# A change to a kernel

A Trainium2 kernel in raw Bass. Each change is traced through the code before it is run; then its result is given, and at the end why.

## The inputs

From the reference program:

~~~python
D_MODEL = 1024
BATCH = 1
SEQ = 256
DEPTH = 1
DEC_BATCH = 8
DEC_SEQ = 1
PAST_LEN = 256
PAGE_SIZE = 128
H_A = 4
DK_A = 128
DV_A = 128
W_A = H_A * DV_A
HGRN_CHUNK = 64
H_B = 4
DK_B = 64
DV_B = 2 * DK_B
QK_B = H_B * 2 * DK_B
W_B = H_B * DV_B
Q_BLOCK = 128
NEG_INF = -1e30
N_EXPERTS = 32
TOP_K = 4
D_FF = D_MODEL
SWIGLU_LIMIT = 7.0
SWIGLU_ALPHA = 1.702
MOE_BLOCK = 128
EPS = 1e-6
IN_SPLITS = (W_A, 2 * W_A, 3 * W_A, 4 * W_A, 4 * W_A + QK_B, 4 * W_A + 2 * QK_B,
             4 * W_A + 2 * QK_B + W_B, 4 * W_A + 2 * QK_B + W_B + D_MODEL)
D_IN = 4 * W_A + 2 * QK_B + W_B + 2 * D_MODEL
kernel_name = 'hgrn2_diffattn_moe_decoder_step'
~~~

The reference program's inputs, by name, type and shape:

~~~text
x_prompt: float32 [1, 256, 1024]
x_sample: float32 [8, 1, 1024]
cache_k: float32 [1, 20, 128, 4, 128]
cache_v: float32 [1, 20, 128, 4, 128]
state_hgrn: float32 [1, 8, 4, 128, 128]
page_table: int32 [8, 2]
c_prompt: float32 [1, 1024]
c_sample: float32 [8, 1024]
w_mod: float32 [1, 1024, 6144]
b_mod: float32 [1, 6144]
g_pre_mix: float32 [1, 1024]
g_post_mix: float32 [1, 1024]
g_pre_ffn: float32 [1, 1024]
g_post_ffn: float32 [1, 1024]
w_in: float32 [1, 1024, 5632]
hgrn_lb: float32 [2, 512]
g_hgrn: float32 [1, 4, 128]
lam_q1: float32 [1, 64]
lam_k1: float32 [1, 64]
lam_q2: float32 [1, 64]
lam_k2: float32 [1, 64]
g_subln: float32 [1, 128]
w_proj_a: float32 [1, 512, 1024]
w_proj_b: float32 [1, 512, 1024]
w_out: float32 [1, 1024, 1024]
w_router: float32 [1, 1024, 32]
b_router: float32 [1, 32]
w_gate_up: float32 [1, 32, 1024, 2048]
b_gate_up: float32 [1, 32, 2048]
w_down: float32 [1, 32, 1024, 1024]
b_down: float32 [1, 32, 1024]
~~~

## The kernel

This version passes the check below. Parts that the changes do not touch are left out, as marked.

~~~python
import math
from contextlib import ExitStack
import numpy as np
import concourse.bass as bass
from concourse import mybir
F32 = mybir.dt.float32
BF16 = mybir.dt.bfloat16
I32 = mybir.dt.int32
U32 = mybir.dt.uint32
ALU = mybir.AluOpType
ACT = mybir.ActivationFunctionType
AX = mybir.AxisListType.X
P = 128
D = 1024
KC = D // P
TP = 256
NS = 8
T = TP + NS
# ... lines 19 to 21 left out
W = H * DV
CHUNK = 64
NHC = TP // CHUNK
# ... lines 25 to 27 left out
E = 32
TOPK = 4
M = 32
MAXB = E + T * TOPK // M + 1
LIMIT = 7.0
ALPHA = 1.702
SIG_MAX = 1.0 / (1.0 + math.exp(-ALPHA * LIMIT))
EPS = 1e-6
LAM_INIT = 0.2
NEG = -1e30
SLOT = 2048
UNIT = 4096
# ... lines 40 to 45 stand in the diff
                ("sbias", PAST + 1), ("pair", 32), ("selt", NS), ("maps", 2), ("lamc", 2)]
CONST = {}
_at = 0
for _n, _w in CONST_WIDTHS:
    CONST[_n] = (_at, _w)
    _at += _w
NCONST = _at
def constants():
# ... lines 54 to 71 left out
    put("scan", np.tile((np.arange(T) % CHUNK != 0) & (np.arange(T) < TP), (P, 1)))
# ... lines 73 to 91 left out
for _i, _u in enumerate(IN_ORDER):
# ... lines 93 to 98 left out
UNIT_AT = {u: n for n, u in enumerate(UNITS)}
# ... lines 100 to 106 left out
AUX = {n: i for i, n in enumerate(AUX_ORDER)}
PROJ_ORDER = [n for u in IN_ORDER for n in IN_NAMES[u]]
PROJ = {n: i for i, n in enumerate(PROJ_ORDER)}
NPROJ = len(PROJ_ORDER)
def build(nc, a, o):
    ctx = ExitStack()
    with ctx:
        def sb(name, shape, dt=F32):
            return ctx.enter_context(nc.sbuf_tensor(name, shape, dt))
        sems = {}
        def S(name):
            if name not in sems:
                sems[name] = ctx.enter_context(nc.semaphore(name))
            return sems[name]
        big = sb("big", [P, (NSLOT - 1) * UNIT])
        late = big[:, 0:8 * SLOT]
        ring = big[:, 8 * SLOT:12 * SLOT]
        low = {}
        at = 12 * SLOT
        for n, w in (("x", NCH * D), ("gates", 2 * KC * T), ("agT", H * T), ("va", 2 * W), ("vb", 2 * W), ("vas", W),
                     ("vbs", W), ("lamv", 256), ("cT", KC * 32), ("vrows", P), ("VTs", 72), ("VT", P)):
            low[n] = big[:, at:at + w]
            at += w
        assert at <= 9 * UNIT, at
# ... lines 131 to 140 left out
        cst = sb("cst", [P, NCONST])
        wide = sb("wide", [P, NCH * D])
        hTG = sb("hTG", [P, KC * T + 2 * D])
        hT = hTG[:, 0:KC * T].rearrange("p (k t) -> p k t", k=KC)
        mod = sb("mod", [P, 3, 512])
        gpost = sb("gpost", [P, 512])
        gpre = sb("gpre", [64, 512])
        G = hTG[:, KC * T:KC * T + 2 * D].rearrange("p (s n) -> p s n", s=2)
        att_even = sb("att", [P, 2, 384])
        tok = sb("tok", [P, W])
        biases = sb("biases", [96, 2 * D], BF16)
        sel = sb("sel", [96, E], BF16)
        zeros = sb("zeros", [96, P], BF16)
        small = sb("small", [P, 672])
        A1 = sb("A1", [P, KC, 9])
# ... lines 156 to 162 stand in the diff
        q_rows = nc.dram_tensor("q_rows", (NS, W), F32, kind="Internal").ap()
        g_rows = nc.dram_tensor("g_rows", (4, 9, D), F32, kind="Internal").ap()
        PB = [ctx.enter_context(nc.psum_tensor(f"PB{i}", [P, 512], F32)) for i in range(8)]
        def C(name, rows=P):
            at, w = CONST[name]
            return cst[0:rows, at:at + w]
# ... lines 169 to 171 left out
        AQ, FG, LN, GC, KK, KD, ET, OA, OB = (
# ... lines 173 to 190 left out
        eps = sb("eps", [P, 1])
# ... lines 192 to 204 left out
        Gf = hTG[:, KC * T:KC * T + 2 * D]
# ... lines 206 to 211 left out
        bias_f = gates[0:E, 0:3 * D]
        bias_t = gates[0:E, 3 * D:4 * D]
        wr = sb("wr", [P, KC, E])
        wrA = C("scan")[:, 0:KC * E].rearrange("p (k e) -> p k e", k=KC)
        br = sb("br", [P, E])
# ... lines 217 to 230 left out
        for n, w in (("ssq", 3), ("rs", 3), ("lb", 12), ("omlb", 4), ("lam", 8), ("egl", 16), ("nm", 16),
                     ("l", 16), ("r", 16), ("snm", 1), ("sl", 1), ("sr", 1), ("top", 24), ("idx", 24),
                     ("idf", 24), ("ge", 12), ("gs", 3), ("gr", 3), ("g", 12), ("grel", 12),
                     ("nb", 32), ("incl", 32), ("cmp", 32), ("first", NCH), ("y2", 6), ("vaT", 32), ("vbT", 32),
# ... lines 235 to 238 left out
        def sv(n, lo=0, hi=None, rows=P, r0=0):
            s, w = sm[n]
            return small[r0:rows, s + lo:s + (w if hi is None else hi)]
        mo = {}
# ... lines 243 to 245 left out
        mo["glu"], mo["lin"], mo["sig"] = (modf[0:64, i * 512:(i + 1) * 512] for i in range(3))
        act_rows = modf[:, 2 * 512:2 * 512 + 256]
        mo["y"] = tok[:, :]
        mo["y_part"] = cst[:, CONST["scan"][0] - 64:CONST["scan"][0] + 448]
        mo["eq"] = attf[:, 0:NCH * TOPK * M]
        mo["Pm"] = attf[:, 384:384 + NCH * M]
        mo["PgT"] = attf[:, 480:480 + T]
        b_down = [modf[:, 0:512], gpost[:, :]]
        gate_T = wr[:, :, :].rearrange("p k e -> p (k e)")[:, 0:NCH * E]
        mo["xT"] = cst[:, dead:dead + 256]
        mo["actT"] = cst[:, dead + 256:dead + 512]
# ... lines 257 to 260 left out
        place = mo["Pm"].rearrange("p (c e) -> p c e", c=NCH)
        ytile = cst[:, dead:dead + D]
        mo["eqG"] = cst[:, dead + 1088:dead + 1472]
        mo["Pg"] = cst[:, dead + 512:dead + 608]
        x1_last = modf[:, 0:D]
        squares = cst[:, dead:dead + 512]
        ffn_scale = [(0, 768, attf), (768, D, C("sbias")[:, 0:256])]
        ffn_shift = [(0, 512, tok[:, :]), (512, D, gpost[:, :])]
        ffn_scale_s = [(0, D, modf[0:NS, 0:D])]
        ffn_shift_s = [(0, 512, modf[0:NS, 1024:1536]), (512, D, gpre[0:NS, :])]
        def x1_of(c):
            return x1_last if c == 1 else x[:, c, :]
# ... lines 273 to 278 stand in the diff
        def acc(c, half):
            return acc_of[c, half][:, :]
        def unit_slot(n):
            if n % NSLOT == NSLOT - 1:
                return hTG[:, 0:UNIT]
            return big[:, (n % NSLOT) * UNIT:(n % NSLOT + 1) * UNIT]
        def unit_landed(n):
            return S(f"w{n % NSLOT}_landed"), 16 * (n // NSLOT + 1)
# ... lines 287 to 305 left out
        def _(sp):
            wmod = a["w_mod"][0].rearrange("(k p) n -> p k n", p=P)
            win = a["w_in"][0].rearrange("(k p) n -> p k n", p=P)
            def load_unit(n):
                e, u = n // NU, n % NU
                if u < 4:
                    src = a["w_gate_up"][0, e, u * 2 * P:(u + 1) * 2 * P, :].rearrange("(p r) n -> p (r n)", r=2)
                else:
                    src = a["w_down"][0, e, (u - 4) * 4 * P:(u - 3) * 4 * P, :].rearrange("(p r) n -> p (r n)", r=4)
                sp.dma_start(unit_slot(n), src).then_inc(unit_landed(n)[0], 16)
            def load_pa():
                w = a["w_proj_a"][0].rearrange("(h p) n -> p h n", p=P)
                sp.wait_ge(S("self_ready"), 1)
                sp.wait_ge(S("pd_ready"), H)
                sp.dma_start(pa_tile[0], w[:, :, 0:512]).then_inc(S("pa0_landed"), 16)
                sp.wait_ge(S("ms_ready"), 1)
                sp.dma_start(pa_tile[1], w[:, :, 512:1024]).then_inc(S("pa1_landed"), 16)
            for dst, src in ((vrows[VC:VC + 8, :], a["c_prompt"].rearrange("a (k p) -> (a k) p", p=P)),
                             (vrows[VC + 8:VC + 72, :], a["c_sample"].rearrange("a (k p) -> (a k) p", p=P)),
                             (ident, a["consts"][:, 0:P])):
                sp.dma_start(dst, src).then_inc(S("small_loaded"), 16)
            sp.dma_start(x[:, 0:2, :], a["x_prompt"][0].rearrange("(c p) d -> p c d", p=P)).then_inc(S("x_loaded"), 16)
            for n, u in enumerate(UNITS):
                if n >= 4:
                    sem, value = after_unit(n - 4)
                    sp.wait_ge(S(sem), value)
# ... lines 332 to 334 left out
                if u[0] == "mod":
                    src = wmod[:, u[2], u[1] * 2048:(u[1] + 1) * 2048]
                elif u[0] == "in":
                    src = win[:, :, u[1] * 512 + u[2] * 256:u[1] * 512 + (u[2] + 1) * 256]
                    dst = dst.rearrange("p (k n) -> p k n", k=KC)
                elif u[0] == "pb":
                    w = a["w_proj_b"][0].rearrange("(h p) n -> p h n", p=P)
                    src = w[:, :, u[1] * 512:(u[1] + 1) * 512]
                    dst = dst.rearrange("p (h n) -> p h n", h=H)
                else:
                    src = a["w_out"][0, u[1] * 256:(u[1] + 1) * 256, :].rearrange("(k p) n -> p k n", p=P)
                    dst = dst.rearrange("p (k n) -> p k n", k=2)
                sp.dma_start(dst, src).then_inc(S(f"piece{n % 4}_landed"), 16)
                if u == ("wo", 1):
                    sp.wait_ge(S("s0_ready"), H)
                    load_unit(0)
                    sp.wait_ge(S("out_stored"), 32)
                    sp.wait_ge(S("oa_gated"), 1)
                    load_unit(8)
            sp.wait_ge(S("merge_full"), 2 * KC)
            sp.wait_ge(S("st_stored"), 16)
            for h in range(2):
                sp.wait_ge(S(f"s0_{h}_stored"), 32)
            for n in range(1, 4):
                load_unit(n)
            sp.wait_ge(S("merge_free"), 2 * KC)
            load_unit(7)
            sp.wait_ge(S("wo_half_used"), 1)
            load_unit(4)
            sp.wait_ge(S("yo_full"), 4)
            load_unit(5)
            sp.wait_ge(S("x_spilled"), 32)
            sp.wait_ge(S("x1_half"), 2 * NCH)
            sp.wait_ge(S("aux_full"), AUX["xa1"] + 1)
            load_unit(6)
            sp.wait_ge(S("aux_full"), AUX["rt1"] + 1)
            load_unit(9)
            sp.wait_ge(S("tab_ready"), 1)
            for n in range(NSLOT, NLOAD):
                e, u = (n - NSLOT) // NU, (n - NSLOT) % NU
# ... lines 375 to 381 stand in the diff
            sp.dma_start(g2r[:, 0, :], bass.AP(g_rows.tensor, 9 * D, [[0, P], [1, D]])).then_inc(S("g2_loaded"), 16)
            for j in range(4):
                cols = slice(j * 256, (j + 1) * 256)
# ... lines 385 to 391 stand in the diff
        @block.gpsimd
        def _(pool):
            pool.dma_start(pgt[0:1, :], a["page_table"].rearrange("(a b) n -> a (b n)", a=1)).then_inc(S("pg_loaded"), 16)
            pool.memset(mod[:, :, :], 0.0).then_inc(S("zeroed"), 1)
            pool.wait_ge(S("zeroed"), 1)
            for j in range(4):
                src = bass.AP(a["b_mod"].tensor, j * 512, [[0, 9], [2048, 3], [1, 512]])
                pool.dma_start(mod[32 * j:32 * j + 9, :, :], src).then_inc(S("bmod_loaded"), 16)
            pool.wait_ge(S("hT_ready"), KC)
            for i, n in enumerate(("lam_q1", "lam_k1", "lam_q2", "lam_k2")):
                pool.dma_start(lamv[:, i, :], bass.AP(a[n].tensor, 0, [[0, P], [1, 64]])).then_inc(S("lam_loaded"), 16)
            pool.dma_start(bias_f[:, 0:2 * D], a["b_gate_up"][0]).then_inc(S("bias_loaded"), 16)
            for j in range(4):
                g = a["g_post_mix"] if j < 2 else a["g_post_ffn"]
                src = bass.AP(g.tensor, (j % 2) * 512, [[0, 32], [1, 512]])
                pool.dma_start(gpost[32 * j:32 * j + 32, :], src).then_inc(S("gpost_loaded"), 16)
            for j in range(2):
                src = bass.AP(a["g_pre_ffn"].tensor, j * 512, [[0, 32], [1, 512]])
                pool.dma_start(gpre[32 * j:32 * j + 32, :], src).then_inc(S("gpost_loaded"), 16)
# ... lines 411 to 415 left out
            def pages(b, dst, cache, sem):
                for g in range(NPG):
                    page = pool.value_load(pgt[0:1, b * NPG + g:b * NPG + g + 1], min_val=0,
                                           max_val=a["cache_k"].shape[1] - 1)
                    src = a[cache][0, bass.ds(page, 1), :, :, :].rearrange("a p h n -> p (a h n)")
                    pool.dma_start(dst[:, b % 2, g, :], src).then_inc(S(f"{sem}{b % 2}_loaded"), 16)
# ... lines 422 to 426 left out
            for b in range(NS):
# ... lines 428 to 430 left out
                src = bass.AP(q_rows.tensor, b * W, [[0, P], [1, W]])
                pool.dma_start(q_all[:, b, :], src).then_inc(S(f"k{b % 2}_loaded"), 16)
# ... lines 433 to 452 left out
            for which, (g, first) in enumerate(((1, 0), (2, 2), (1, 2), (2, 0))):
# ... lines 454 to 459 left out
            pool.dma_start(G[:, 0, :], bass.AP(g_rows.tensor, 0, [[0, P], [1, D]])).then_inc(S("g1_loaded"), 16)
# ... lines 461 to 466 left out
            for which, parts in ((2, ffn_shift), (3, ffn_scale)):
                for lo, hi, dst in parts:
                    pool.dma_start(dst, bass.AP(g_rows.tensor, which * 9 * D + lo, [[0, P], [1, hi - lo]])
                                   ).then_inc(S("ffn_loaded"), 16)
            pool.wait_ge(S("x1_ready"), 1)
            pool.dma_start(x_spill[TP:T, :], x[0:NS, 2, :]).then_inc(S("x_spilled"), 16)
# ... lines 473 to 475 left out
            pool.dma_start(x_spill[P:TP, :], x1_last).then_inc(S("last_spilled"), 16)
# ... lines 477 to 480 left out
                pool.tensor_tensor(xn[:, 1, lo:hi], xn[:, 1, lo:hi], row, ALU.add).then_inc(S("h2_ready"), 1)
            pool.wait_ge(S("h2_ready"), NCH + 2)
            pool.wait_ge(S("aux_full"), AUX["xb1"] + 1)
            pool.wait_ge(S("last_spilled"), 16)
            for j in range(4):
# ... lines 486 to 494 stand in the diff
                if AUX[name] >= 3:
                    pe.wait_ge(S("aux_free"), AUX[name] - 2)
                return aux(name)
            def full(mm):
                mm.then_inc(S("aux_full"), 1)
            def unit(*key):
                n = UNIT_AT[key]
                pe.wait_ge(S(f"piece{n % 4}_landed"), 16 * (n // 4 + 1))
# ... lines 503 to 519 left out
            def mods_after(u, half):
                for _ in range(MODS_AFTER[2 * IN_ORDER.index(u) + half]):
# ... lines 522 to 533 left out
            def in_T(u, *between):
                for j, name in enumerate(IN_NAMES[u]):
# ... lines 536 to 548 left out
            def in_tok(u, *between):
                names = IN_NAMES[u]
                banks = [proj_bank(n) for n in names]
                for half in range(2):
                    w = unit("in", u, half)
                    for c in range(2):
                        for k in range(KC):
                            mm = pe.matmul(banks[c][:, half * 256:(half + 1) * 256], hT[:, k, c * P:(c + 1) * P],
                                           w[:, k * 256:(k + 1) * 256], start=(k == 0), stop=(k == KC - 1))
                        if half:
                            mm.then_inc(S("proj_full"), 1)
                        for step in between[3 * half + c]:
                            step[0](*step[1:])
                    for k in range(KC):
                        j = k % 4
                        mm = pe.matmul(banks[2][32 * j:32 * j + 32, half * 256:(half + 1) * 256], hT[:, k, T - 32:T],
                                       w[:, k * 256:(k + 1) * 256], start=(k < 4), stop=(k >= 4))
                    mm.then_inc(S("proj_full" if half else "tok_half"), 1)
                    mods_after(u, half)
                    for step in between[3 * half + 2]:
# ... lines 569 to 611 left out
            def rows_from(name, src, cols, n):
                bank = begin(name)
                pe.wait_ge(S("proj_free"), PROJ["bq3" if src is QT else "bk3"] + 1)
# ... lines 615 to 745 left out
            def branch(name, src, first):
                for s in range(KC):
# ... lines 748 to 751 left out
                    else:
                        pe.wait_ge(S(f"pa{s // 4}_landed"), 16)
# ... lines 754 to 819 left out
            for c in range(2):
                for half in range(2):
                    zero(acc(c, half), 512)
# ... lines 823 to 833 left out
            def down_biases():
                pe.wait_ge(S("bdown_loaded"), 16 * 8)
                pe.wait_ge(S("gate_T_ready"), 1)
                for c in range(2):
                    for half in range(2):
                        for j in range(4):
                            rows = slice(32 * j, 32 * j + 32)
                            pe.matmul(acc(c, half)[rows, :], gate_T[rows, c * E:(c + 1) * E], b_down[half][rows, :],
                                      start=False, stop=False, tile_position=(32 * j, 32 * j))
                for j in range(4):
                    rows = slice(32 * j, 32 * j + 32)
                    pe.matmul(ACC2[rows, 0:256], gate_T[rows, 2 * E:3 * E],
                              b_down[j // 2][rows, (j % 2) * 256:(j % 2 + 1) * 256],
                              start=False, stop=False, tile_position=(32 * j, 32 * j))
            def groups(row):
                return row.rearrange("p (t u h j c) -> p t j h u c", t=2, u=2, h=2, j=2)
            def gather():
                for c in range(NCH):
                    for j in range(4):
                        by_row = xn[:, c, :].rearrange("t (u g i r) -> t g u r i", u=4, g=4, r=2)[:, j]
                        mm = pe.matmul(MISC[32 * j:32 * j + 32, 0:256], mo["Pm"][:, c * M:(c + 1) * M],
                                       by_row, start=(c == 0), stop=(c == NCH - 1))
                mm.then_inc(S("gathered"), 1)
            def scatter_prompt(last, chunks=(0, 1)):
                for c in chunks:
                    for half in range(2):
                        rows = slice(64 * half + 32 * c, 64 * half + 32 * c + 32)
                        mm = pe.matmul(acc(c, half), mo["PgT"][rows, c * P:(c + 1) * P], mo["y"][rows, :],
                                       start=False, stop=last, tile_position=(64 * half + 32 * c, 0))
                return mm
            def scatter_samples(last):
                for j in range(4):
                    rows = slice(32 * j, 32 * j + 32)
                    mm = pe.matmul(ACC2[32 * j:32 * j + NS, 0:256], mo["PgT"][rows, TP:T],
                                   mo["y"][rows, (j % 2) * 256:(j % 2 + 1) * 256], start=False, stop=last,
                                   tile_position=(32 * j, 32 * j))
                mm.then_inc(S("scattered"), 1)
            def gates_T():
                for c in range(NCH):
                    n = rows_of[c]
                    for j in range(4):
                        mm = pe.matmul(GU[32 * j:32 * j + 32, c * P:c * P + n], mo["Pg"][0:n, c * M:(c + 1) * M],
                                       ident[0:n, 0:n], start=True, stop=True, tile_position=(0, 32 * j))
                mm.then_inc(S("gates_turned"), 1)
            def gate_up(e, b):
# ... lines 879 to 883 left out
                    for u in range(4):
                        pe.wait_ge(*unit_landed(e * NU + u))
                        w = unit_slot(e * NU + u)
                        for r in range(2):
                            for j in range(4):
                                mm = pe.matmul(GU[32 * j:32 * j + 32, :], mo["xT"][:, (2 * u + r) * M:(2 * u + r + 1) * M],
                                               groups(w[:, r * 2 * D:(r + 1) * 2 * D])[:, j // 2, j % 2],
                                               start=False, stop=(u == 3 and r == 1))
                        mm.then_inc(S("w_used"), 1)
            def rest(e, b):
                    pe.wait_ge(S("P_ready"), b + 2)
                    pe.wait_ge(S("y_ready"), b + 1)
                    gather()
                    scatter_prompt(False)
                    scatter_samples(False)
                    pe.wait_ge(S("pg_ready"), b + 1)
                    pe.wait_ge(S("gu_free"), b + 1)
                    pe.wait_ge(S("sig_ready"), b + 1)
# ... lines 902 to 910 stand in the diff
                                               w[:, r * D + half * 512:r * D + (half + 1) * 512],
                                               start=(u == 0 and r < 2), stop=(u == 1 and r >= 2))
                        mm.then_inc(S("w_used"), 1)
            pe.wait_ge(S("P_ready"), 1)
            pe.wait_ge(S("h2_ready"), NCH + 2)
            gather()
            pe.wait_ge(S("aux_free"), AUX["rt1"] + 1)
            zero(ACC2, 256)
# ... lines 919 to 922 left out
            for e in range(E):
                if e == 2:
                    down_biases()
                if e == 0:
                    with pe.Fori(0, blocks_of_first) as b:
                        gate_up(e, b)
                        pe.wait_ge(S("tab_ready"), 1)
                        pe.reg_load(blocks_of_first, tab[0:1, 1:2])
                        rest(e, b)
                    continue
                first = pe.value_load(tab[0:1, e:e + 1], min_val=0, max_val=MAXB)
                last = pe.value_load(tab[0:1, e + 1:e + 2], min_val=1, max_val=MAXB)
                with pe.Fori(first, last) as b:
# ... lines 936 to 946 stand in the diff
            mm.then_inc(S("samples_summed"), 1)
        @block.scalar
        def _(act):
            chain = {}
            def do(ins, sem="act_link"):
                chain[sem] = chain.get(sem, 0) + 1
                ins.then_inc(S(sem), 1)
                act.wait_ge(S(sem), chain[sem])
            for dst, src in ((vrows[VG1:VG1 + 8, :], a["g_pre_mix"].rearrange("a (k p) -> (a k) p", p=P)),
# ... lines 956 to 959 left out
                act.dma_start(dst, src).then_inc(S("small_loaded"), 16)
# ... lines 961 to 965 left out
            for c in range(NCH):
                n = rows_of[c]
                do(act.activation(hTf[0:n, 0:D], x[0:n, c, :], ACT.Square,
                                  accum_out=sv("ssq", c, c + 1, n)))
            do(act.activation(sv("rs"), sv("ssq"), ACT.Sqrt, scale=1.0 / D, bias=eps[:, :]), "rms_ready")
            act.wait_ge(S("vt_ready"), 2)
            do(act.activation(sv("lb", 4, 12), sv("lb", 4, 12), ACT.Exp), "lbe_ready")
            for k in range(KC):
# ... lines 974 to 976 left out
                act.nop().then_inc(S("aux_free"), 1)
# ... lines 978 to 983 left out
            def prompt_exp(h, m):
                i = 2 * h + m
                act.wait_ge(S("s_ready"), i + 1)
                for q, (lo, hi) in enumerate(((0, P), (P, 3 * P))):
                    c = 2 * i + q
                    s = att[h % 2][:, m, lo:hi]
                    do(act.activation(s, s, ACT.Exp, bias=sv("nm", c, c + 1), accum_out=sv("l", c, c + 1)), "p_ready")
# ... lines 991 to 1005 left out
            act.dma_start(o[3][0, 0].rearrange("(c p) h n -> p c (h n)", p=P), vb[:, :, :]).then_inc(S("out_stored"), 16)
# ... lines 1007 to 1015 left out
            act.dma_start(o[6][0, :, 0].rearrange("b h n -> b (h n)"), vbs[:, :]).then_inc(S("out_stored"), 16)
# ... lines 1017 to 1020 left out
            for j, (h, m) in enumerate(((1, 0), (1, 1), (2, 0), (2, 1))):
# ... lines 1022 to 1040 left out
            do(act.activation(sP, sP, ACT.Exp, bias=sv("snm", rows=64), accum_out=sv("sl", rows=64)), "sp_ready")
# ... lines 1042 to 1045 left out
            for j in range(KC):
                if j == 3:
                    act.wait_ge(S("ob_ready"), 1)
                    do(act.activation(KDf, OBf, ACT.Square), "sqb_ready")
# ... lines 1050 to 1055 left out
            do(act.activation(ETf, OAf, ACT.Square), "sqa_ready")
            act.wait_ge(S("aux_free"), AUX["na0"])
            for i in range(3):
# ... lines 1059 to 1061 left out
                act.nop().then_inc(S("aux_free"), 1)
            do(act.activation(RAf, RAf, ACT.Exp, scale=-0.5), "hrms_ready")
            def y_square(c, i):
                n = rows_of[c]
                if c == 2:
                    act.wait_ge(S("aux_full"), AUX[f"ys{i}"] + 1)
                    src = aux(f"ys{i}")
                else:
                    act.wait_ge(S("yo_full"), 2 * c + i + 1)
                    src = PB[2 * c + i]
                do(act.activation(squares[0:n, :], src[0:n, :], ACT.Square,
                                  accum_out=sv("y2", 2 * c + i, 2 * c + i + 1, n)), "squares_ready")
            def x1T_copy(c, i, name):
# ... lines 1075 to 1077 left out
                act.nop().then_inc(S("aux_free"), 1)
            act.wait_ge(S("rows_stored"), 144)
            for step, c in enumerate(CHUNKS):
# ... lines 1081 to 1088 left out
                do(act.activation(sv("rs", c, c + 1, n), sv("rs", c, c + 1, n), ACT.Sqrt, scale=1.0 / D,
                                  bias=eps[0:n, :]), "roots_ready")
                for i in range(2):
                    act.wait_ge(S("x1_half"), 2 * step + i + 1)
                    cols = slice(i * 512, (i + 1) * 512)
                    do(act.activation(squares[0:n, :], x1_of(c)[0:n, cols], ACT.Square,
                                      accum_out=sv("s2", 2 * c + i, 2 * c + i + 1, n)), "squares_ready")
# ... lines 1096 to 1100 left out
                do(act.activation(sv("rs2", c, c + 1, n), sv("rs2", c, c + 1, n), ACT.Sqrt, scale=1.0 / D,
                                  bias=eps[0:n, :]), "roots_ready")
            for step, c in enumerate(CHUNKS):
                n = rows_of[c]
                act.wait_ge(S("top_ready"), step + 1)
                do(act.activation(sv("ge", 4 * c, 4 * c + 4, n), sv("top", 8 * c, 8 * c + 4, n), ACT.Exp,
                                  bias=sv("gr", c, c + 1, n), accum_out=sv("gs", c, c + 1, n)), "ge_ready")
            act.wait_ge(S("last_spilled"), 16)
            act.wait_ge(S("tab_ready"), 1)
            nblocks = act.value_load(tab[0:1, E:E + 1], min_val=1, max_val=MAXB)
            with act.Fori(0, nblocks) as b:
                act.wait_ge(S("w_used"), b * NU + 4)
                act.activation(mo["sig"], GU[0:64, :], ACT.Sigmoid, scale=ALPHA).then_inc(S("sig_ready"), 1)
                act.wait_ge(S("gates_turned"), b + 2)
                act.activation(mo["PgT"], GU[:, 0:T], ACT.Copy).then_inc(S("pgT_ready"), 1)
                act.wait_ge(S("w_used"), b * NU + NU)
                act.wait_ge(S("y_ready"), b + 1)
# ... lines 1118 to 1139 stand in the diff
            act.wait_ge(S("out_stored"), 16 * 4)
            act.wait_ge(S("samples_stored"), 16 * 4)
            act.wait_ge(S("tok_stored"), 16 * 3)
            act.wait_ge(S("st_stored"), 16)
            for h in range(2):
                act.wait_ge(S(f"s0_{h}_stored"), 32)
        @block.vector
        def _(dve):
            chain = {}
            def do(ins, sem="dve_link"):
                chain[sem] = chain.get(sem, 0) + 1
                ins.then_inc(S(sem), 1)
                dve.wait_ge(S(sem), chain[sem])
# ... lines 1153 to 1155 left out
            def ts(out, in_, s1, s2, op0, op1=None, sem="dve_link"):
                do(dve.tensor_scalar(out, in_, s1, s2, op0, op1) if op1 is not None
                   else dve.tensor_scalar(out, in_, s1, None, op0), sem)
            def tt(out, x0, x1, op, sem="dve_link"):
                do(dve.tensor_tensor(out, x0, x1, op), sem)
            def stt(out, x0, s, x1, op0, op1, sem="dve_link"):
                do(dve.scalar_tensor_tensor(out, x0, s, x1, op0, op1), sem)
            def copy(out, in_, sem="dve_link"):
# ... lines 1164 to 1169 left out
            dve.nop().then_inc(S("aux_free"), 1)
            dve.nop().then_inc(S("vt_ready"), 1)
# ... lines 1172 to 1175 left out
            dve.nop().then_inc(S("vt_ready"), 1)
# ... lines 1177 to 1180 left out
            do(dve.reciprocal(sv("rs"), sv("rs")))
            for c in range(NCH):
                n = rows_of[c]
                ts(xn[0:n, c, :], x[0:n, c, :], sv("rs", c, c + 1, n), None, ALU.mult)
            dve.nop().then_inc(S("xn_ready"), 1)
            def mod_rows(g):
# ... lines 1187 to 1196 left out
                else:
                    tt(mod[64:128, g, :], mod[64:128, g, :], gpost[64:128, :], ALU.mult)
                    stt(mod[0:64, g, :], mod[0:64, g, :], 1.0, gpre[:, :], ALU.add, ALU.mult)
                dve.nop().then_inc(S("mod_free"), 1)
            def scale_cols(A, b4, kind, gains):
                src = b4.rearrange("p (q j r) -> p j q r", q=4, j=4)[:, 2 * kind:2 * kind + 2, :, 0:9]
                for j in range(2):
                    g = VT[:, gains + 4 * j:gains + 4 * j + 4].unsqueeze(2).to_broadcast([P, 4, 9])
                    stt(A[:, 4 * j:4 * j + 4, :], src[:, j], 1.0, g, ALU.add, ALU.mult)
            def shift_cols(SH, b4, kind):
                src = b4.rearrange("p (q j r) -> p j q r", q=4, j=4)[:, 2 * kind:2 * kind + 2, :, 0:9]
                for j in range(2):
                    copy(SH[:, 4 * j:4 * j + 4, :], src[:, j])
            def free():
                dve.nop().then_inc(S("aux_free"), 1)
# ... lines 1212 to 1217 left out
            tt(hT[:, :, TP:T], hT[:, :, TP:T], A1[:, :, 1:9], ALU.mult)
            tt(hT[:, :, TP:T], hT[:, :, TP:T], SH1[:, :, 1:9], ALU.add)
            for k in range(KC):
                ts(hT[:, k, 0:TP], hT[:, k, 0:TP], A1[:, k, 0:1], SH1[:, k, 0:1], ALU.mult, ALU.add, sem="hT_ready")
# ... lines 1222 to 1230 left out
            dve.nop().then_inc(S("lam_dots"), 1)
            dve.wait_ge(S("bias_loaded"), 16)
            ts(bias_f[:, D:2 * D], bias_f[:, D:2 * D], 1.0, None, ALU.add)
            for i in range(2):
                cols = slice(i * D, (i + 1) * D)
# ... lines 1236 to 1240 left out
            def rows_out(name, dst, ready=None):
                copy(dst, bank(name)[0:dst.shape[0], 0:dst.shape[1]])
                free()
                if ready:
                    dve.nop().then_inc(S(ready), 1)
            def query(b):
# ... lines 1247 to 1251 left out
                dve.nop().then_inc(S("k_used"), 1)
            def biased(h, m):
# ... lines 1254 to 1261 left out
                dve.nop().then_inc(S("s_ready"), 1)
            def difference(h):
# ... lines 1264 to 1267 left out
                for q, (lo, hi) in enumerate(((0, P), (P, 3 * P))):
                    r0, r1 = sv("r", 4 * h + q, 4 * h + q + 1), sv("r", 4 * h + 2 + q, 4 * h + 3 + q)
                    ts(s[:, 0, lo:hi], s[:, 0, lo:hi], r0, None, ALU.mult)
                    stt(pr(h)[:, lo:hi], s[:, 1, lo:hi], r1, s[:, 0, lo:hi], ALU.mult, ALU.add)
                dve.nop().then_inc(S("pd_ready"), 1)
# ... lines 1273 to 1312 left out
            dve.nop().then_inc(S("f_ready"), 1)
# ... lines 1314 to 1319 left out
            dve.nop().then_inc(S("gc_ready"), 1)
            probs(1)
            for h in range(H):
                last = GC[:, h, CHUNK - 1:TP:CHUNK].unsqueeze(2).to_broadcast([P, NHC, CHUNK])
                tt(LN[:, h, 0:TP].rearrange("p (c t) -> p c t", c=NHC), last,
                   GC[:, h, 0:TP].rearrange("p (c t) -> p c t", c=NHC), ALU.subtract)
            dve.nop().then_inc(S("gd_ready"), 1)
# ... lines 1327 to 1330 left out
            dve.nop().then_inc(S("hg_qk"), 1)
# ... lines 1332 to 1337 left out
            dve.nop().then_inc(S("self_ready"), 1)
# ... lines 1339 to 1342 left out
            dve.nop().then_inc(S("ss_ready"), 1)
            dve.wait_ge(S("egl_ready"), 1)
            tt(LN[:, :, 0:TP], LN[:, :, 0:TP], KK[:, :, 0:TP], ALU.mult)
            dve.nop().then_inc(S("hg_k2"), 1)
# ... lines 1347 to 1356 left out
            dve.nop().then_inc(S("pair_ready"), 1)
# ... lines 1358 to 1383 left out
            def sample_state(h):
# ... lines 1385 to 1392 left out
                dve.nop().then_inc(S("s0_ready"), 1)
            def head_sum(branch, msf):
                for i in range(3):
                    cols = slice(i * 352, (i + 1) * 352)
                    ts(msf[:, cols], bank(f"n{branch}{i}")[:, 0:352], 1.0 / DV, None, ALU.mult)
                    free()
                dve.nop().then_inc(S("ms_ready"), 1)
            def head_norm(branch, OT, ms, msf):
# ... lines 1401 to 1406 left out
                dve.nop().then_inc(S("oF_ready"), 1)
# ... lines 1408 to 1417 left out
            dve.nop().then_inc(S("state_ready"), 1)
# ... lines 1419 to 1433 left out
            dve.nop().then_inc(S("ob_ready"), 1)
# ... lines 1435 to 1450 left out
            dve.nop().then_inc(S("oa_ready"), 1)
# ... lines 1452 to 1461 left out
            dve.nop().then_inc(S("oa_gated"), 1)
# ... lines 1463 to 1474 left out
            def y_gain(c, i):
# ... lines 1476 to 1478 left out
                cols = slice(i * 512, (i + 1) * 512)
                src = bank(f"ys{i}") if c == 2 else PB[2 * c + i]
# ... lines 1481 to 1488 left out
            def residual(c):
# ... lines 1490 to 1492 left out
                for i in range(2):
                    cols = slice(i * 512, (i + 1) * 512)
                    stt(x1_of(c)[0:n, cols], xn[0:n, c, cols], sv("rs", c, c + 1, n), x[0:n, c, cols], ALU.mult, ALU.add,
                        "x1_half")
                dve.nop().then_inc(S("x1_ready"), 1)
# ... lines 1498 to 1506 left out
            def h2_rows(c):
                n = rows_of[c]
                dve.wait_ge(S("ffn_loaded"), 16 * 7)
                for lo, hi, row in ffn_scale_s if c == 2 else ffn_scale:
                    stt(xn[0:n, c, lo:hi], x[0:n, c, lo:hi], sv("rs2", c, c + 1, n), row, ALU.mult, ALU.mult)
                for lo, hi, row in ffn_shift_s if c == 2 else ffn_shift:
                    tt(xn[0:n, c, lo:hi], xn[0:n, c, lo:hi], row, ALU.add)
                dve.nop().then_inc(S("h2_ready"), 1)
            def read_logits(c):
                n = rows_of[c]
                at = E if c == 2 else 0
                stt(lg[0:n, c, :], bank(f"rt{c}")[0:n, 0:E], sv("rs2", c, c + 1, n), sv("lcon", at, at + E, n),
# ... lines 1519 to 1530 left out
            def top_less(c):
                n = rows_of[c]
                ts(sv("gr", c, c + 1, n), sv("top", 8 * c, 8 * c + 1, n), -1.0, None, ALU.mult, sem="top_ready")
# ... lines 1534 to 1547 left out
            tt(hT[:, :, TP:T], bank("xs")[:, 0:KC * NS].rearrange("p (k b) -> p k b", k=KC), A2[:, :, 1:9], ALU.mult)
            dve.nop().then_inc(S("xsT_ready"), 1)
# ... lines 1550 to 1564 left out
            for lo, hi, row in ffn_scale:
                stt(xn[:, 1, lo:hi], x1_last[:, lo:hi], sv("rs2", 1, 2), row, ALU.mult, ALU.mult)
            dve.nop().then_inc(S("h2_ready"), 1)
# ... lines 1568 to 1570 left out
            eq3 = mo["eq"].rearrange("p (g m) -> p g m", m=M)
            g3 = sv("grel").unsqueeze(2).to_broadcast([P, NCH * TOPK, M])
            ge3 = sv("ge").unsqueeze(2).to_broadcast([P, NCH * TOPK, M])
            eq_sum = mo["eq"].rearrange("p (c k m) -> p c m k", c=NCH, k=TOPK)
            P3 = mo["Pm"].rearrange("p (c m) -> p c m", c=NCH)
            eqG3 = mo["eqG"].rearrange("p (g m) -> p g m", m=M)
            eqG_sum = mo["eqG"].rearrange("p (c k m) -> p c m k", c=NCH, k=TOPK)
            Pg3 = mo["Pg"].rearrange("p (c m) -> p c m", c=NCH)
            pos = bank("pos")[:, 0:NCH * E].rearrange("p (c e) -> p c e", c=NCH)
            stt(sv("first"), pos[:, :, 0], 1.0, mask[:, :, 0], ALU.add, ALU.mult)
            do(dve.scalar_tensor_tensor(P3, C("iota_slot").unsqueeze(1).to_broadcast([P, NCH, M]), 1.0,
                                        sv("first").unsqueeze(2).to_broadcast([P, NCH, M]), ALU.add, ALU.is_equal), "P_ready")
            over = mo["eq"][:, 0:9 * E].rearrange("p (e s) -> p e s", e=E)
            dve.wait_ge(S("totals_full"), 1)
            tt(over, GU[:, 0:E].unsqueeze(2).to_broadcast([P, E, 9]),
               C("steps").unsqueeze(1).to_broadcast([P, E, 9]), ALU.is_gt, "totals_read")
            do(dve.memset(mo["PgT"], 0.0), "pgT_ready")
            dve.wait_ge(S("gathered"), 1)
            dve.transpose(mo["xT"], MISC[:, 0:256]).then_inc(S("xT_ready"), 1)
            do(dve.tensor_reduce(sv("nb"), over, AX, ALU.add))
# ... lines 1591 to 1596 stand in the diff
            top_less(1)
            do(dve.memset(mo["y"], 0.0), "y_ready")
            dve.nop().then_inc(S("gates_turned"), 1)
            tt(sv("cmp"), sv("incl"), sv("nb"), ALU.subtract)
            stt(place, sv("cmp").unsqueeze(1).to_broadcast([P, NCH, E]), float(M), pos, ALU.mult, ALU.add)
# ... lines 1602 to 1607 left out
            for step, c in enumerate(CHUNKS):
                n = rows_of[c]
                dve.wait_ge(S("ge_ready"), step + 1)
                do(dve.reciprocal(sv("gs", c, c + 1, n), sv("gs", c, c + 1, n)))
                ts(sv("ge", 4 * c, 4 * c + 4, n), sv("ge", 4 * c, 4 * c + 4, n), sv("gs", c, c + 1, n), None, ALU.mult)
                pick = picked[:, c, :, :]
                tt(pick[0:n], onehot[0:n, c, :, :], sv("ge", 4 * c, 4 * c + 4, n).unsqueeze(2).to_broadcast([n, TOPK, E]), ALU.mult)
                do(dve.tensor_reduce(lg[0:n, c, :], pick[0:n].rearrange("p k e -> p e k"), AX, ALU.add))
            do(dve.transpose(gate_T, lg.rearrange("p c e -> p (c e)")))
            for j in range(1, 4):
                copy(gate_T[32 * j:32 * j + 32, 2 * E:3 * E], gate_T[0:32, 2 * E:3 * E])
# ... lines 1619 to 1625 stand in the diff
                dve.wait_ge(S("grel_moved"), b + 1)
                dve.tensor_tensor(eq3, iota, g3, ALU.is_equal).then_inc(S("eq_ready"), 1)
                dve.wait_ge(S("eq_ready"), b + 1)
                dve.wait_ge(S("gathered"), b + 1)
                dve.tensor_reduce(P3, eq_sum, AX, ALU.add).then_inc(S("P_ready"), 1)
                dve.wait_ge(S("gates_turned"), b + 1)
                dve.tensor_reduce(Pg3, eqG_sum, AX, ALU.add).then_inc(S("pg_ready"), 1)
                dve.wait_ge(S("w_used"), b * NU + 4)
                dve.tensor_scalar(mo["lin"], GU[64:128, :], 1.0 + LIMIT, 1.0 - LIMIT, ALU.min, ALU.max
# ... lines 1635 to 1637 left out
                dve.scalar_tensor_tensor(mo["lin"], GU[0:64, :], LIMIT, mo["lin"], ALU.min, ALU.mult
                                         ).then_inc(S("gu_free"), 1)
                dve.wait_ge(S("gu_free"), b + 1)
                for h in range(2):
                    cols = slice(h * 256, (h + 1) * 256)
                    mm = dve.scalar_tensor_tensor(act_rows[64 * h:64 * h + 64, :], mo["sig"][:, cols], SIG_MAX,
                                                  mo["lin"][:, cols], ALU.min, ALU.mult)
                mm.then_inc(S("act_ready"), 1)
                dve.wait_ge(S("act_ready"), b + 1)
                dve.transpose(mo["actT"].rearrange("p (k m) -> p k m", m=M),
# ... lines 1648 to 1679 stand in the diff
        "w_router", "b_router", "w_gate_up", "b_gate_up", "w_down", "b_down"]
_OUTS = [(1, TP, D), (NS, 1, D), (1, 1, TP, H, DV), (1, 1, TP, H, DV), (1, 1, H, P, DV),
         (1, NS, 1, H, DV), (1, NS, 1, H, DV), (1, NS, H, P, DV)]
def kernel(**inputs):
    import concourse.bacc as bacc
# ... lines 1685 to 1692 left out
    outs = [nc.dram_tensor(f"out_{i}", s, F32, kind="ExternalOutput").ap() for i, s in enumerate(_OUTS)]
# ... lines 1694 to 1696 left out
~~~

## The check

Each version is built for the chip and then run in the instruction-level simulator with its race detector on. The run must end, and the outputs must be finite and agree with the reference within bounds. A version can fail by a data race, a semaphore race, a deadlock, NaN or inf, wrong values, a read of memory that it has not written, or a refusal by the build. The simulator fills memory that was never written with NaN and refuses most reads of bytes that still belong to an earlier tile.

## Change 1, to the kernel above

~~~diff
--- before.py
+++ after.py
@@ -40,6 +40,7 @@
 NSLOT = 10
 NU = 6
 NLOAD = E * NU
+LAST_ROWS = [(0, 2), (2, 3), (3, 4)]
 D_IN = 5632
 CONST_WIDTHS = [("ident", 128), ("ones", 128), ("tri", 128), ("iota_slot", M), ("iota_e", E), ("onehot_e", E),
                 ("steps", 9), ("slot", 1), ("causal", 128), ("bias", H * 384), ("scan", T),
@@ -156,7 +157,7 @@
         SH1 = sb("SH1", [P, KC, 9])
         A2 = sb("A2", [P, KC, 9])
         SH2 = sb("SH2", [P, KC, 9])
-        tab = sb("tab", [1, E + 1], I32)
+        tab = sb("tab", [1, E + 2], I32)
         used_tab = sb("used_tab", [1, E], I32)
         pgt = sb("pgt", [1, NS * NPG], I32)
         x_spill = nc.dram_tensor("x_spill", (T, D), F32, kind="Internal").ap()
@@ -273,6 +274,7 @@
         x1r = big[:, 3 * UNIT:3 * UNIT + NCH * D].rearrange("p (c d) -> p c d", c=NCH)
         g2r = big[:, 4 * UNIT:4 * UNIT + 2 * D].rearrange("p (s d) -> p s d", s=2)
         outr = big[:, 5 * UNIT:5 * UNIT + NCH * D].rearrange("p (c d) -> p c d", c=NCH)
+        out_sq = big[:, 2 * UNIT:2 * UNIT + 512]
         acc_of = {(0, 0): PB[0], (0, 1): PB[1], (1, 0): PB[2], (1, 1): PB[3]}
         GU = PB[4]
         DN, MISC, ACC2 = (PB[5 + ((AUX["pos"] + 1) + i) % 3] for i in range(3))
@@ -375,7 +377,13 @@
                 if n == NSLOT or u == 0:
                     before = sp.value_load(used_tab[0:1, e:e + 1], min_val=0, max_val=NU * MAXB)
                 sp.wait_ge(S("w_used"), before + (u + 1))
-                load_unit(n)
+                if n < NLOAD - 1:
+                    load_unit(n)
+                else:
+                    src = a["w_down"][0, E - 1, 4 * P:8 * P, :].rearrange("(p r) n -> p (r n)", r=4)
+                    for i, (r0, r1) in enumerate(LAST_ROWS):
+                        cols = slice(r0 * D, r1 * D)
+                        sp.dma_start(unit_slot(n)[:, cols], src[:, cols]).then_inc(S(f"last{i}_landed"), 16)
             before = sp.value_load(used_tab[0:1, E - 2:E - 1], min_val=0, max_val=NU * MAXB)
             sp.wait_ge(S("w_used"), before + NU)
             sp.dma_start(x1r[:, 0:2, :], x_spill[0:TP, :].rearrange("(c p) d -> p c d", p=P)).then_inc(S("x1_back"), 16)
@@ -385,7 +393,7 @@
                 sp.dma_start(x1r[32 * j:32 * j + NS, 2, 0:256], x_spill[TP:T, cols]).then_inc(S("x1_back"), 16)
                 sp.dma_start(g2r[32 * j:32 * j + NS, 1, 0:256], g_rows[1, 1:9, cols]).then_inc(S("g2_loaded"), 16)
             for j in range(2):
-                sp.wait_ge(S("final_ready"), 2)
+                sp.wait_ge(S("samples_ready"), 1)
                 sp.dma_start(o[1][:, 0, j * 256:(j + 1) * 256], outr[32 * j:32 * j + NS, 2, 0:256]
                              ).then_inc(S("samples_stored"), 16)
             sp.wait_ge(S("samples_stored"), 64)
@@ -486,9 +494,6 @@
                 for half in range(2):
                     pool.dma_start(b_down[half][32 * j:32 * j + 32, :], a["b_down"][0, :, half * 512:(half + 1) * 512]
                                    ).then_inc(S("bdown_loaded"), 16)
-            pool.wait_ge(S("x1_back"), 80)
-            pool.wait_ge(S("scaled"), 1)
-            pool.tensor_tensor(outr[:, 0, :], outr[:, 0, :], x1r[:, 0, :], ALU.add).then_inc(S("first_ready"), 1)
         @block.tensor
         def _(pe):
             def begin(name):
@@ -902,9 +907,15 @@
                     gates_T()
                     pe.wait_ge(S("actT_ready"), b + 1)
                     for u in range(2):
-                        pe.wait_ge(*unit_landed(e * NU + 4 + u))
+                        in_pieces = e * NU + 4 + u == NLOAD - 1
+                        if not in_pieces:
+                            pe.wait_ge(*unit_landed(e * NU + 4 + u))
                         w = unit_slot(e * NU + 4 + u)
                         for r in range(4):
+                            if in_pieces:
+                                for i, (r0, _r1) in enumerate(LAST_ROWS):
+                                    if r == r0:
+                                        pe.wait_ge(S(f"last{i}_landed"), 16)
                             for half in range(2):
                                 j = 2 * half + r % 2
                                 mm = pe.matmul(DN[32 * j:32 * j + 32, :], mo["actT"][:, (4 * u + r) * M:(4 * u + r + 1) * M],
@@ -936,11 +947,21 @@
                     gate_up(e, b)
                     rest(e, b)
             nblocks = pe.value_load(tab[0:1, E:E + 1], min_val=1, max_val=MAXB)
-            pe.wait_ge(S("y_ready"), nblocks + 1)
             pe.wait_ge(S("pgT_ready"), nblocks + 1)
+            pe.wait_ge(S("y_copied"), nblocks)
             pe.matmul(GU[0:32, 0:P], C("onehot_e"), ident, start=True, stop=True)
-            scatter_samples(True)
-            scatter_prompt(True).then_inc(S("scattered"), 1)
+            for j in range(4):
+                rows = slice(64 * (j // 2), 64 * (j // 2) + 64)
+                mm = pe.matmul(ACC2[32 * j:32 * j + NS, 0:256], mo["PgT"][rows, TP:T],
+                               mo["y_part"][rows, (j % 2) * 256:(j % 2 + 1) * 256], start=False, stop=True,
+                               tile_position=(64 * (j // 2), 32 * j))
+            mm.then_inc(S("scattered"), 1)
+            for c in range(2):
+                for half in range(2):
+                    rows = slice(64 * half, 64 * half + 64)
+                    mm = pe.matmul(acc(c, half), mo["PgT"][rows, c * P:(c + 1) * P], mo["y_part"][rows, :],
+                                   start=False, stop=True, tile_position=(64 * half, 0))
+                mm.then_inc(S("scattered"), 1)
             pe.wait_ge(S("m2_ready"), 1)
             for j in range(4):
                 mm = pe.matmul(GU[32 * j:32 * j + 32, 0:1], C("onehot_e"), sv("y2", 4, 5), start=True, stop=True)
@@ -1118,22 +1139,24 @@
                 act.activation(mo["y_part"], DN[:, :], ACT.Copy).then_inc(S("y_copied"), 1)
             do(act.activation(sv("sl"), eps[:, :], ACT.Sqrt))
             act.wait_ge(S("scattered"), nblocks + 1)
-            do(act.activation(outr[:, 2, 0:256], ACC2[:, 0:256], ACT.Square, accum_out=sv("y2", 4, 5)), "m2_ready")
-            act.wait_ge(S("scattered"), nblocks + 2)
+            do(act.activation(out_sq[:, 0:256], ACC2[:, 0:256], ACT.Square, accum_out=sv("y2", 4, 5)), "m2_ready")
             for c in range(2):
+                act.wait_ge(S("scattered"), nblocks + 2 + c)
                 for half in range(2):
-                    do(act.activation(outr[:, c, half * 512:(half + 1) * 512], acc(c, half), ACT.Square,
+                    do(act.activation(out_sq, acc(c, half), ACT.Square,
                                       accum_out=sv("y2", 2 * c + half, 2 * c + half + 1)), "m2_ready")
+            def root(c):
                 act.wait_ge(S("m2_summed"), c + 1)
                 do(act.activation(sv("rs", c, c + 1), sv("ssq", c, c + 1), ACT.Sqrt, scale=1.0 / D,
                                   bias=eps[:, :]), "mrms_ready")
+            root(0)
             act.wait_ge(S("samples_summed"), 1)
             do(act.activation(sv("rs", 2, 3), GU[:, 0:1], ACT.Sqrt, scale=1.0 / D, bias=eps[:, :]), "mrms_ready")
-            act.wait_ge(S("first_ready"), 1)
-            act.dma_start(o[0][0, 0:P, :], outr[:, 0, :]).then_inc(S("out_stored"), 16)
-            act.wait_ge(S("final_ready"), 1)
-            act.dma_start(o[0][0, P:TP, :], outr[:, 1, :]).then_inc(S("out_stored"), 16)
-            act.wait_ge(S("final_ready"), 2)
+            root(1)
+            for c in range(2):
+                act.wait_ge(S("final_ready"), c + 1)
+                act.dma_start(o[0][0, c * P:(c + 1) * P, :], outr[:, c, :]).then_inc(S("out_stored"), 16)
+            act.wait_ge(S("samples_ready"), 1)
             for j in range(2, 4):
                 act.dma_start(o[1][:, 0, j * 256:(j + 1) * 256], outr[32 * j:32 * j + NS, 2, 0:256]
                               ).then_inc(S("samples_stored"), 16)
@@ -1591,6 +1614,7 @@
             do(dve.tensor_tensor_scan(sv("incl"), C("ones")[:, 0:E], sv("nb"), 0.0, ALU.mult, ALU.add))
             do(dve.memset(tab[0:1, :], 0))
             copy(tab[0:1, 1:E + 1], sv("incl", rows=1))
+            ts(tab[0:1, E + 1:E + 2], sv("incl", E - 1, E, rows=1), -1.0, None, ALU.add)
             ts(used_tab[0:1, :], sv("incl", rows=1), -1.0, float(NU), ALU.add, ALU.mult)
             dve.nop().then_inc(S("tab_ready"), 1)
             top_less(0)
@@ -1619,7 +1643,8 @@
             dve.nop().then_inc(S("gate_T_ready"), 1)
             dve.wait_ge(S("last_spilled"), 16)
             nblocks = dve.value_load(tab[0:1, E:E + 1], min_val=1, max_val=MAXB)
-            with dve.Fori(0, nblocks) as b:
+            before_last = dve.value_load(tab[0:1, E + 1:E + 2], min_val=1, max_val=MAXB)
+            def expert_block(b):
                 dve.tensor_tensor(eqG3, eq3, ge3, ALU.mult).then_inc(S("eqG_ready"), 1)
                 dve.tensor_scalar(sv("grel"), sv("grel"), float(-M), None, ALU.add).then_inc(S("grel_moved"), 1)
                 dve.wait_ge(S("eqG_ready"), b + 1)
@@ -1648,32 +1673,42 @@
                               act_rows.rearrange("p (u i r) -> p u r i", u=2, r=4)).then_inc(S("actT_ready"), 1)
                 dve.wait_ge(S("gathered"), b + 2)
                 dve.transpose(mo["xT"], MISC[:, 0:256]).then_inc(S("xT_ready"), 1)
+            with dve.Fori(0, before_last) as b:
+                expert_block(b)
                 dve.wait_ge(S("y_copied"), b + 1)
                 for j in range(4):
                     rows, other = slice(32 * j, 32 * j + 32), slice(32 * (j ^ 1), 32 * (j ^ 1) + 32)
                     mm = dve.tensor_tensor(mo["y"][rows, :], DN[rows, :], mo["y_part"][other, :], ALU.add)
                 mm.then_inc(S("y_ready"), 1)
+            expert_block(before_last)
             dve.wait_ge(S("x1_back"), 80)
             dve.wait_ge(S("g2_loaded"), 80)
-            for c in range(2):
+            def gained(c):
+                for half in range(2):
+                    cols = slice(half * 512, (half + 1) * 512)
+                    tt(outr[:, c, cols], acc(c, half), g2r[:, 0, cols], ALU.mult)
+            def summed(c):
                 dve.wait_ge(S("m2_ready"), 2 * c + 3)
                 tt(sv("ssq", c, c + 1), sv("y2", 2 * c, 2 * c + 1), sv("y2", 2 * c + 1, 2 * c + 2), ALU.add,
                    "m2_summed")
-                dve.wait_ge(S("mrms_ready"), c + 1)
+            def finished(c):
                 do(dve.reciprocal(sv("rs", c, c + 1), sv("rs", c, c + 1)))
-                for half in range(2):
-                    cols = slice(half * 512, (half + 1) * 512)
-                    stt(outr[:, c, cols], acc(c, half), sv("rs", c, c + 1), g2r[:, 0, cols], ALU.mult, ALU.mult)
-                if c == 0:
-                    dve.nop().then_inc(S("scaled"), 1)
-                else:
-                    tt(outr[:, c, :], outr[:, c, :], x1r[:, c, :], ALU.add)
-                    dve.nop().then_inc(S("final_ready"), 1)
+                stt(outr[:, c, :], outr[:, c, :], sv("rs", c, c + 1), x1r[:, c, :], ALU.mult, ALU.add, "final_ready")
+            dve.wait_ge(S("scattered"), nblocks + 1)
+            tt(outr[:, 2, 0:256], ACC2[:, 0:256], g2r[:, 1, 0:256], ALU.mult)
+            dve.wait_ge(S("scattered"), nblocks + 2)
+            gained(0)
+            summed(0)
+            dve.wait_ge(S("scattered"), nblocks + 3)
+            gained(1)
+            summed(1)
+            dve.wait_ge(S("mrms_ready"), 1)
+            finished(0)
+            dve.wait_ge(S("mrms_ready"), 2)
+            do(dve.reciprocal(sv("rs", 2, 3), sv("rs", 2, 3)))
             dve.wait_ge(S("mrms_ready"), 3)
-            do(dve.reciprocal(sv("rs", 2, 3), sv("rs", 2, 3)))
-            stt(outr[:, 2, 0:256], ACC2[:, 0:256], sv("rs", 2, 3), g2r[:, 1, 0:256], ALU.mult, ALU.mult)
-            tt(outr[:, 2, 0:256], outr[:, 2, 0:256], x1r[:, 2, 0:256], ALU.add)
-            dve.nop().then_inc(S("final_ready"), 1)
+            finished(1)
+            stt(outr[:, 2, 0:256], outr[:, 2, 0:256], sv("rs", 2, 3), x1r[:, 2, 0:256], ALU.mult, ALU.add, "samples_ready")
 _INS = ["x_prompt", "x_sample", "cache_k", "cache_v", "state_hgrn", "page_table", "c_prompt", "c_sample",
         "w_mod", "b_mod", "g_pre_mix", "g_post_mix", "g_pre_ffn", "g_post_ffn", "w_in", "hgrn_lb", "g_hgrn",
         "lam_q1", "lam_k1", "lam_q2", "lam_k2", "g_subln", "w_proj_a", "w_proj_b", "w_out",
~~~

### Trace

1. The hunks in order.
   - `LAST_ROWS` is new.
   - `tab` grows from E+1 to E+2 words.
   - `out_sq` names 512 words of `big` at 2*UNIT.
   - SP loads the last unit (n=191) in three DMAs on `last0..2_landed`.
   - SP's sample stores wait on `samples_ready`.
   - Pool loses its add and the `scaled`/`first_ready` pair.
   - PE waits per piece in the last down unit.
   - PE's final scatter reads `y_part` with K=64 and raises `scattered` three times.
   - ACT squares go to `out_sq`, and the roots are reordered.
   - DVE writes `tab[E+1]` and peels the last block.
   - DVE's tail applies the gain to PSUM first and adds the residual afterwards.

2. `tab[0:1, E+1:E+2]` comes from `sv("incl", E-1, E, rows=1)` minus 1. It is written after the memset and the copy, and each of the three is followed by its own wait through `do`. `tab_ready` follows. `before_last` = nblocks-1, loaded on DVE itself later in program order. With E=32 its minimum of 1 needs two blocks. Growth is 4 bytes, so no space sum is needed.

3. Unit 191: slot 191 % 10 = 1.
   - The loop gives (191-10)=181, so e=30, u=1. The wait `before + (u + 1)` is for unit 181, the previous holder of slot 1.
   - The source rows 4P..8P equal `(u-4)*4*P` to `(u-3)*4*P` for u=5.
   - The pieces cover columns 0..2D, 2D..3D and 3D..4D.
   - PE has `in_pieces` true only at 31*6+4+1=191. It waits `last0` before r=0 (covering r=0 and r=1), `last1` before r=2 and `last2` before r=3.
   - Each semaphore has one DMA and reaches 16 once, so a second trip of expert 31's loop still passes. Nothing else waits for `w1_landed` at unit 191's value. This closes.

4. The peeled loop counts. `y_ready` starts at 1 from the memset, and the loop runs nblocks-1 trips, so it ends at nblocks.
   - ACT's and PE's last trip (b=nblocks-1) wait for `b + 1` = nblocks. Satisfied.
   - `expert_block(before_last)` still raises P_ready, pg_ready, gu_free and actT_ready for the last block.
   - Its `gathered >= b+2` = nblocks+1 is met by the first gather plus one per block.
   - PE's old wait for `y_ready` nblocks+1 is gone, replaced by `y_copied` nblocks, which ACT raises once per trip. No deadlock here.

5. Are the values of the final scatter right? DN rows 32j hold j = 2*half + r%2, so rows 64*half..+64 of `y_part` are two partial sums for that half. `gates_T` repeats the gates in all four 32-row groups, so PgT has the same weights in both. Contracting 64 rows therefore adds the partials.
   - Prompt: acc(c, half) takes rows 64*half, right for c=0 and c=1.
   - Samples: for j=3 the rows are 64..127 and the columns 256..511, that is, output columns 768..1023, right.
   - Operands start at partitions 0 or 64 and outputs at 32j, matching `tile_position`.
   - ACC2 receives two row tiles, but in different quadrants. acc(c,0) and acc(c,1) are different banks.

6. The dummy GU matmul writes a bank that ACT read for PgT (`pgT_ready` nblocks+1 is awaited) and DVE read for `lin` (`gu_free` is awaited in `rest`). Ordered.

7. Buffers of the tail: slot 2 last held unit 182 (expert 30, u=2), and unit 192 does not exist, so `out_sq` is free once PE has passed it. ACT reaches it after `scattered` nblocks+1. `outr` (slot 5) held unit 185, also finished. ACT no longer writes `outr`, so DVE's early write there meets no ACT write. g2r and x1r are awaited at 80 each: 16 + 4*16.

8. Tail semaphores.
   - `m2_ready` goes 1 (samples), 2 and 3 (c=0), 4 and 5 (c=1); `summed(c)` waits 2c+3 = 3 and 5.
   - `mrms_ready` goes root(0)=1, samples=2, root(1)=3; DVE waits 1, 2, 3 in that use.
   - `final_ready` reaches 2 and `samples_ready` 1; the stores wait for these.
   - `out_stored` and `samples_stored` keep their totals of 64.
   - No remaining printed wait names `scaled` or `first_ready`.

9. PSUM access in the tail. ACT: `act.wait_ge(S("scattered"), nblocks + 1)`, then Square over `ACC2[:, 0:256]`. DVE: `dve.wait_ge(S("scattered"), nblocks + 1)`, then `tt(outr[:, 2, 0:256], ACC2[:, 0:256], ...)`. Does anything order these two reads? DVE does not wait for `m2_ready` until `summed(0)`, after `gained(0)`. In the tail ACT first waits for DVE in `root(0)`, after all its squares. So nothing does. Both read all four quadrants of one bank, released by the same increment.

10. The same holds for the prompt. ACT waits for nblocks+2 and squares PB0 then PB1; DVE waits for nblocks+2 and multiplies PB0 then PB1. At nblocks+3 the pair is PB2 and PB3. The old code had DVE read acc(c) only after `mrms_ready` c+1, hence after both squares of c, and ACC2 after `mrms_ready` 3. The change removes that order for five banks.

11. Is read against read harmless? The Trainium skill's PSUM page says not: two different engines on one bank and quadrant at once raise a collision, a ScalarE read beside a VectorE read included, and readers mostly get wrong data. The expert block's first pair, Sigmoid on `GU[0:64]` beside DVE on `GU[64:128]`, uses different quadrants; the new tail does not. PE meanwhile writes other banks than those being read, so the collision is between ACT and DVE alone.

12. Weighing: loads, counts, values and buffers close. What remains is the unordered ACT and DVE reads of ACC2, met first, then PB0 to PB3. No data is overwritten by them, so a detector that considers only writes would let the version through; by the chip's rule it is a bank conflict. The forecast is a PSUM bank conflict, first at ACC2, with real doubt over whether read pairs are reported.

Verdict before the run: it fails with a data race (chance of passing: 46 in 100).

### Result

The version failed with a data race.

~~~text
PsumBankConflict: PSUM bank conflict (core 0): DVE READ(PB7) and the earlier Activation READ(PB7) both use PSUM bank 7, partitions 0-31, and nothing orders them: the earlier instruction is Activation instruction #272 and engine DVE is only synchronized with Activation instructions through #270.
Prior Instruction I-7590 : ACT Activation wait:S[scattered]>=R[Activation_tmp_7587] out=[dt.float32@big_set+8192:[[36864, 128], [1, 256]], dt.float32@small_set+314:[[672, 128], [1, 1]]] in=[dt.float32@PB7_set:[[512, 128], [1, 256]], 0, 1, 0] func=ActivationFunctionType.Square  update:S[m2_ready]++1
Current Instruction I-8762 : DVE TensorTensor wait:S[scattered]>=R[DVE_tmp_8759] out=[dt.float32@big_set+22528:[[36864, 128], [1, 256]]] in=[dt.float32@PB7_set:[[512, 128], [1, 256]], dt.float32@big_set+17408:[[36864, 128], [1, 256]]] op=AluOpType.mult  update:S[dve_link]++1
~~~

## Trying a fix

Step 9 found this fault: PB7 is ACC2, Activation #272 is its Square, and DVE, synchronized only through #270, is the gain multiply. Step 10 adds PB0 to PB3. Each DVE read needs a wait for that bank's `m2_ready`, which ACT already raises: 1, then 2 to 5.

~~~diff
--- before.py
+++ after.py
@@ -1687,4 +1687,5 @@
                 for half in range(2):
                     cols = slice(half * 512, (half + 1) * 512)
+                    dve.wait_ge(S("m2_ready"), 2 * c + half + 2)
                     tt(outr[:, c, cols], acc(c, half), g2r[:, 0, cols], ALU.mult)
             def summed(c):
@@ -1696,4 +1697,5 @@
                 stt(outr[:, c, :], outr[:, c, :], sv("rs", c, c + 1), x1r[:, c, :], ALU.mult, ALU.add, "final_ready")
             dve.wait_ge(S("scattered"), nblocks + 1)
+            dve.wait_ge(S("m2_ready"), 1)
             tt(outr[:, 2, 0:256], ACC2[:, 0:256], g2r[:, 1, 0:256], ALU.mult)
             dve.wait_ge(S("scattered"), nblocks + 2)
~~~

The five multiplies now follow the squares of their banks, at counts 1 to 5. ACT raises all five before its first `m2_summed` wait, so no cycle arises, and one engine raises them in order. The gain still precedes the root and the pieces stay. No memory is added. The remaining risk is a hidden fault in the values of the 64-row scatter or in the final stores; both recount correctly, so a pass is likely. Chance of passing: 88 in 100.

The patched version passed the check.

The pass confirms the order on ACC2 and the values of the 64-row scatter, in the simulator and not on a chip. It cures the fault: each gain multiply follows the square of its own bank, and the gain stays ahead of the root. Given up is the chance for DVE to read a bank before ACT squares it. The hunk for PB0 to PB3 was not tested alone, so its need is not proven by a run.

## Why change 1 failed

The Trainium skill's PSUM page decides the case: two engines on one bank and quadrant at once collide, a ScalarE read beside a VectorE read included, with error status and mostly wrong read data. Before the change, the `mrms_ready` waits held DVE's reads behind the squares. A chip would be harmed where the reads overlap, which the shared release makes likely; it was not run on one.

The trace in hindsight. The forecast was right, and step 9 decided it, with step 11 for the rule on two reads.

Recounted, these hold: unit 191 in slot 1, `gathered` nblocks+1, `y_ready` ending at nblocks, `m2_ready` 3 and 5, and 80 for each load.

Step 2 rested partly on a guess, since the body of `copy` is left out. The doubt in step 12 is settled: the checker does report a pair of reads. The conflicts of step 10 on PB0 to PB3 were never reported, because the check stopped at ACC2; the patched version orders those too.

To carry over. When a change removes the wait that kept two engines' accesses to one PSUM bank and quadrant apart, look for another wait or chain of waits that orders them, even where both only read. One producer increment releasing both engines orders neither against the other.
